# A change to a kernel

A Trainium2 kernel in raw Bass. Each change is traced through the code before it is run; then its result is given, and at the end why.

## The inputs

From the reference program:

~~~python
D_MODEL = 1024
BATCH = 1
SEQ = 1024
DEPTH = 2
HEAD_DIM = 64
N_RET_HEADS = 6
N_GM_HEADS = 4
N_FOX_HEADS = 6
D_RET = N_RET_HEADS * HEAD_DIM
D_GM = N_GM_HEADS * HEAD_DIM
D_FOX = N_FOX_HEADS * HEAD_DIM
D_MIX = D_RET + D_GM + D_FOX
CHUNK = 128
D_FF = 2816
CONV_W = 3
ROPE_BASE = 10000.0
EPS = 1e-6
NEG_INF = -1e30
SPLIT_SIZES = (D_RET, D_RET, D_RET, D_RET, D_GM, D_GM, D_FOX, D_FOX, D_FOX, N_FOX_HEADS)
D_IN = sum(SPLIT_SIZES)
kernel_name = "hybrid_retention_gmlp_fox_block"
_drawn_inputs = setup_inputs
def setup_inputs(seed: int = 0) -> dict:
    key = jax.random.key(seed)
    ks = jax.random.split(key, 20)
    L, D = DEPTH, D_MODEL
    def nrm(k, shape, s):
        return jax.random.normal(k, shape, jnp.float32) * s
    return {
        "x": nrm(ks[0], (BATCH, SEQ, D), 1.0),
        "c": nrm(ks[1], (BATCH, D), 1.0),
        "ada_w": nrm(ks[2], (L, D, 6 * D), 0.5 * D ** -0.5),
        "ada_b": nrm(ks[3], (L, 6 * D), 0.02),
        "norm1_g": 1.0 + nrm(ks[4], (L, D), 0.02),
        "w_in": nrm(ks[5], (L, D, D_IN), D ** -0.5),
        "ret_norm_g": 1.0 + nrm(ks[6], (L, N_RET_HEADS, HEAD_DIM), 0.02),
        "gm_ln_g": 1.0 + nrm(ks[7], (L, D_GM), 0.02),
        "gm_ln_b": nrm(ks[8], (L, D_GM), 0.02),
        "gm_ws": nrm(ks[9], (L, N_GM_HEADS, CHUNK, CHUNK), CHUNK ** -0.5),
        "gm_bs": 1.0 + nrm(ks[10], (L, N_GM_HEADS, CHUNK), 0.02),
        "fox_qn_g": 1.0 + nrm(ks[11], (L, HEAD_DIM), 0.02),
        "fox_kn_g": 1.0 + nrm(ks[12], (L, HEAD_DIM), 0.02),
        "fox_bf": jax.random.uniform(ks[13], (L, N_FOX_HEADS), jnp.float32, 2.0, 6.0),
        "w_o": nrm(ks[14], (L, D_MIX, D), D_MIX ** -0.5),
        "norm2_g": 1.0 + nrm(ks[15], (L, D), 0.02),
        "w_up": nrm(ks[16], (L, D, 2 * D_FF), D ** -0.5),
        "conv_w": nrm(ks[17], (L, CONV_W, 2 * D_FF), CONV_W ** -0.5),
        "conv_b": nrm(ks[18], (L, 2 * D_FF), 0.02),
        "w_down": nrm(ks[19], (L, D_FF, D), D_FF ** -0.5),
    }
def setup_inputs(seed=0):
    import zlib
    import numpy as np
    out = dict(_drawn_inputs(seed))
    spreads = {}
    factors = {'norm1_g': 6.683,
     'ret_norm_g': 8.0,
     'gm_ln_g': 8.0,
     'gm_ln_b': 8.0,
     'gm_bs': 8.0,
     'fox_qn_g': 8.0,
     'fox_kn_g': 8.0,
     'norm2_g': 6.637,
     'conv_b': 7.145}
    for name, (base, spread) in spreads.items():
        noise = np.random.default_rng([zlib.crc32(name.encode()), seed]).standard_normal(out[name].shape)
        drawn = base * np.exp(spread * noise) if base else spread * noise
        out[name] = __import__('jax').numpy.asarray(drawn.astype(out[name].dtype))
    for name, factor in factors.items():
        out[name] = (out[name] * factor).astype(out[name].dtype)
    return out
~~~

## The kernel

This version passes the check below. Parts that the changes do not touch are left out, as marked.

~~~python
from contextlib import ExitStack
import concourse.bass as bass
from concourse import mybir
import numpy as np
F32 = mybir.dt.float32
F32R = mybir.dt.float32r
BF16 = mybir.dt.bfloat16
ALU = mybir.AluOpType
ACT = mybir.ActivationFunctionType
AX = mybir.AxisListType
P = 128
D = 1024
S = 1024
L = 2
KT = D // P
# ... lines 16 to 23 left out
GROUPS = (6, 5)
EPS = 1e-6
MROW, CROW = 96, 64
C3 = 3 * P
CV = DG + 6
MASK = -1e30
MIX_EARLY = (0, 1, 3, 4, 5, 6)
# ... lines 31 to 39 stand in the diff
            self.start[phase] = at
            at += trips * per_trip.get(phase, 0)
        self.head, at = at, 0
        for phase, trips in self.ROUND:
# ... lines 44 to 58 stand in the diff
        if self.n.get(phase, 0):
            v = v + trip * (self.n[phase] * self.unit)
        return v + (base * self.unit + (self.unit == 1))
def units():
    return [(h, g, j, max(0, j - 4 * g) * P) for h in range(2) for g in range(2) for j in range(4 * g + 4)]
def build(nc, t):
    ctx = ExitStack()
    with ctx:
        base = (nc.sbuf_base + 63) // 64 * 64
        top = [base]
        def at(name, shape, dt, offset):
            return nc.alloc_sbuf_tensor_at(name, shape, dt, offset=offset)
        def put(name, shape, dt=F32):
            size = int(np.prod(shape[1:])) * (2 if dt == BF16 else 4)
            o = top[0]
            top[0] = o + (size + 31) // 32 * 32
            return at(name, shape, dt, o)
        hhi = put("hhi", [P, KT, S], F32R)
        hlo_at = top[0]
        hlo = put("hlo", [P, KT, S], F32R)
        mixr = at("mixr", [P, KT, S], F32, hlo_at)
        WCOL = KT * C3
        whi_at, wlo_at = [], []
        whi, wlo, wraw = [], [], []
# ... lines 83 to 104 left out
        qdec = put("qdec", [P, PAIRS, P])
        kdec = put("kdec", [P, PAIRS, 2])
# ... lines 107 to 113 stand in the diff
        rg = put("rg", [P, PAIRS])
        fg = put("fg", [DH, 2])
# ... lines 116 to 120 left out
        fss = put("fss", [P, 32])
# ... lines 122 to 125 left out
        g_at = top[0]
# ... lines 127 to 130 left out
        e_at = top[0]
# ... lines 132 to 159 left out
        rkT = at("rkT", [P, S], F32, e_at + 28672)
        sil = at("sil", [P, S], F32, e_at + 32768)
# ... lines 162 to 183 stand in the diff
            dict(gm=3, pair=22, wo=4, **updn),
            dict(gm=2, pair=11),
# ... lines 186 to 189 left out
        free = [Tally(sem(f"free{b}"), **n) for b, n in enumerate([
            dict(gm=5, pair=10, wo=4, **updn),
            dict(gm=5, pair=9),
            dict(gm=3, pair=22, wo=4, **updn),
            dict(gm=2, pair=11),
            dict(gm=3, pair=21, **dn),
# ... lines 196 to 199 left out
        w_raw = [Tally(sem("w_raw0"), 16, gm=1, pair=1, wo=2, **blocks),
                 Tally(sem("w_raw1"), 16, gm=1, pair=1, wo=1, **blocks)]
        w_hi = [Tally(sem("w_hi0"), gm=4, pair=4, wo=8, **blocks), Tally(sem("w_hi1"), gm=4, pair=4, wo=4, **blocks)]
        w_lo = [Tally(sem("w_lo0"), gm=4, pair=4, wo=8, **blocks), Tally(sem("w_lo1"), gm=4, pair=4, wo=4, **blocks)]
# ... lines 204 to 216 stand in the diff
        fg_scaled = Tally(sem("fg_scaled"), gm=1)
        prep = Tally(sem("prep"), norm1=9)
# ... lines 219 to 242 left out
        r_sq = Tally(sem("r_sq"), pair=1)
        r_rs = Tally(sem("r_rs"), pair=1)
        r_mix = Tally(sem("r_mix"), pair=2)
        st_half = Tally(sem("st_half"), pair=7)
        mix_in = Tally(sem("mix_in"), 16, last=6)
        y_lin = Tally(sem("y_lin"), upA=2, upB=2)
        y_cv = Tally(sem("y_cv"), upA=2, upB=2)
        y_silu = Tally(sem("y_silu"), upA=1, upB=1)
# ... lines 251 to 261 stand in the diff
            for tally in tallies:
                eng.sem_inc(tally.sem, 1)
        def own(eng):
            eng.sem_inc(passed[eng.engine], 1)
        def banks(lead):
# ... lines 267 to 288 stand in the diff
            for k, name in enumerate(("ident", "ones", "bones", "cos", "sin", "decay", "qdec", "kdec", "cdec")):
                dst = dict(ident=ident, ones=ones, bones=bones, cos=cos, sin=sin, decay=decay, qdec=qdec,
                           kdec=kdec, cdec=cdec)[name]
# ... lines 292 to 305 stand in the diff
                sp.wait_ge(full[6].sem, full[6].at(n1))
                own(sp)
                sp.dma_start(chunk(wraw[1], DG, KT), t["w_gu"][l]).then_inc(w_raw[1].sem, 16)
# ... lines 309 to 330 left out
                last = (l, "last")
                sp.wait_ge(full[6].sem, full[6].at(last, 1))
                own(sp)
                sp.wait_ge(mix_out.sem, mix_out.at(last))
                own(sp)
                sp.wait_ge(f_out.sem, f_out.at(last))
# ... lines 337 to 348 stand in the diff
                            sp.wait_ge(full[2 * b].sem, full[2 * b].at(pos))
                            own(sp)
                            sp.wait_ge(full[4 + 2 * b].sem, full[4 + 2 * b].at(pos))
                            own(sp)
                            sp.dma_start(chunk(wraw[b], P, KT), t["w_up"][l, f, b]).then_inc(w_raw[b].sem, 16)
                    def down(pos, n, o, following):
                        for b in range(2):
                            sp.wait_ge(full[2 * b].sem, full[2 * b].at(pos))
                            own(sp)
# ... lines 358 to 371 stand in the diff
                               base=0, pattern=[[-1, P]], channel_multiplier=1).then_inc(mask_set, 1)
            pool.affine_select(out=maskT.ap(), in_=maskT.ap(), compare_op=ALU.is_ge, fill=MASK,
                               base=0, pattern=[[1, P]], channel_multiplier=-1).then_inc(mask_set, 1)
            with pool.Fori(0, L) as l:
                n1 = (l, "norm1")
# ... lines 377 to 423 left out
                def pair(pos, p, last):
# ... lines 425 to 441 left out
                    pool.dma_start(mixd[bass.ds(p, 1)].rearrange("a p s -> p (a s)"), ry.ap()).then_inc(mix_out.sem, 16)
                with pool.Fori(0, PAIRS - 1) as p:
# ... lines 444 to 453 stand in the diff
            own(pool)
            pool.dma_start(t["out"], x.ap()).then_inc(out_done, 16)
            pool.wait_ge(out_done, 16)
        @block.tensor
        def _(pe):
# ... lines 459 to 483 left out
            def norm(pos, acc, sq):
                pe.wait_ge(free[6].sem, free[6].at(pos))
                pe.wait_ge(free[7].sem, free[7].at(pos))
                pe.wait_ge(acc_step.sem, acc_step.at(pos))
                for s in range(2):
                    pe.matmul(ps[:, 6 + s, :], ones.ap(), acc[:, s * HALF:(s + 1) * HALF], start=True, stop=False)
                pe.wait_ge(sq_done.sem, sq_done.at(pos))
                for s in range(2):
                    mm = pe.matmul(ps[:, 6 + s, :], ones.ap(), sq[1][:, s * HALF:(s + 1) * HALF], start=False, stop=True)
                mm.then_inc(full[6].sem, 1)
# ... lines 494 to 496 left out
            with pe.Fori(0, L) as l:
# ... lines 498 to 501 left out
                    pe.wait_ge(h_lo.sem, h_lo.at((l, "norm1"), k + 1))
# ... lines 503 to 544 left out
                    pe.wait_ge(prep.sem, prep.at((l, "norm1"), 9))
# ... lines 546 to 652 left out
                for o in range(KT):
                    lead = 2 * (o % 2)
                    b, c, first, cols = ((0, o, 0, C3), (1, o - 3, 0, C3), (0, o - 6, 4, 2 * P))[o // 3]
                    pe.wait_ge(free[lead].sem, free[lead].at(wo, o // 2))
                    if o % 3 == 0:
                        pe.wait_ge(w_lo[b].sem, w_lo[b].at(wo, first + 4))
                    def ready(k):
                        pe.wait_ge(h_lo.sem, h_lo.at(wo, MIX_ORDER.index(k) + 1))
# ... lines 661 to 675 stand in the diff
                                    features(*w[b], part=(k,), done=(k == KT - 1))
                    def down(pos, n, o, following):
                        for b in range(2):
# ... lines 679 to 686 stand in the diff
        @block.scalar
        def _(act):
            def split_hi(b, pos, pieces, size, k=0, raw=0):
                act.wait_ge(w_raw[b].sem, w_raw[b].at(pos, raw + 1))
                n = size // pieces
                for i in range(pieces):
                    act.copy(whi[b][:, i * n:(i + 1) * n], wraw[b][:, i * n:(i + 1) * n]).then_inc(w_hi[b].sem, 1)
            def norm(pos, shift, before_stats):
                before_stats()
                act.wait_ge(full[6].sem, full[6].at(pos, 1))
                act.activation(rstd.ap(), banks(6), ACT.Ln, scale=1.0 / D, bias=epsc.ap()).then_inc(free[6].sem, 1)
                act.wait_ge(free[6].sem, free[6].at(pos, 1))
                act.activation(rstd.ap(), rstd.ap(), ACT.Exp, scale=-0.5).then_inc(rstd_done.sem, 1)
                for k in range(KT):
                    act.wait_ge(h_full.sem, h_full.at(pos, k + 1))
# ... lines 702 to 710 stand in the diff
                if k >= 2:
                    act.wait_ge(acc_step.sem, k + 1)
# ... lines 713 to 719 stand in the diff
                for i in range(TT):
# ... lines 721 to 741 left out
                def pair(pos, following, last):
                    act.wait_ge(wg_raw.sem, wg_raw.at(pos, 1))
                    act.copy(wghi.ap(), wgraw.ap()).then_inc(wg_hi.sem, 1)
                    act.wait_ge(prep.sem, prep.at((l, "norm1"), 9))
# ... lines 746 to 771 left out
                    for u, (h, g, j, t0) in enumerate(units()):
                        b = 2 + u % 4
                        seen[b] += 1
# ... lines 775 to 792 stand in the diff
                    act.activation(rsq.ap(), banks(0), ACT.Square).then_inc(r_sq.sem, 1)
                    act.copy(ry.ap(), banks(0)).then_inc(free[0].sem, 1)
# ... lines 795 to 800 left out
                wo = (l, "wo")
# ... lines 802 to 807 stand in the diff
                        act.wait_ge(acc_step.sem, acc_step.at(wo, o))
# ... lines 809 to 849 stand in the diff
                n = size // pieces
                for i in range(pieces):
                    dve.wait_ge(w_hi[b].sem, w_hi[b].at(pos, k + i + 1))
                    c = slice(i * n, (i + 1) * n)
                    dve.tensor_tensor(wlo[b][:, c], wraw[b][:, c], whi[b][:, c].bitcast(F32), ALU.subtract)\
                        .then_inc(w_lo[b].sem, 1)
# ... lines 856 to 869 left out
            def add_squares(acc, slot, step_pos, k, sq_pos, n):
                dve.wait_ge(sq_done.sem, sq_done.at(sq_pos, n))
                dve.wait_ge(acc_step.sem, acc_step.at(step_pos, k - 1))
# ... lines 873 to 898 stand in the diff
                dve.wait_ge(acc_step.sem, k + 2)
                dve.tensor_tensor(acc1.ap(), acc1.ap(), sq1[k % 2].ap(), ALU.add).then_inc(acc_step.sem, 1)
            with dve.Fori(0, L) as l:
# ... lines 902 to 909 stand in the diff
                for i in range(TT):
# ... lines 911 to 948 left out
                def pair(pos, p, following, last):
                    dve.wait_ge(wg_hi.sem, wg_hi.at(pos, 1))
                    dve.tensor_tensor(wglo.ap(), wgraw.ap(), wghi[:, :].bitcast(F32), ALU.subtract).then_inc(wg_lo.sem, 1)
                    dve.wait_ge(prep.sem, prep.at((l, "norm1"), 9))
# ... lines 953 to 998 left out
                    for h in range(2):
                        dve.tensor_scalar(kd[:, :, h * DH:(h + 1) * DH], rot[:, :, 2 + h, :],
# ... lines 1001 to 1006 stand in the diff
                        dve.wait_ge(pv_done.sem, pv_done.at(pos, done))
                        bank = 6 + g if h == 0 else g
                        if n:
                            before = (free[6].sem, free[6].at(pos, 2)), (free[7].sem, free[7].at(pos, 1)), \
                                (free[0].sem, free[0].at(pos, 9))
                            dve.wait_ge(*before[n - 1])
                        dve.reciprocal(rden.ap(), ps[DH:P, bank, :]).then_inc(den_inv.sem, 1)
# ... lines 1014 to 1022 stand in the diff
                    for n in range(TT):
                        dve.wait_ge(y_done.sem, y_done.at(pos, max(0, n - 1)))
                        dve.tensor_tensor(qd[n % 2].ap(), rqT[:, n * P:(n + 1) * P], qp, ALU.mult).then_inc(qd_done.sem, 1)
# ... lines 1026 to 1071 left out
                for o in range(KT):
                    lead = 2 * (o % 2)
                    dve.wait_ge(full[lead].sem, full[lead].at(wo, o // 2 + 1))
                    dve.scalar_tensor_tensor(x[:, o, :], banks(lead), mcol[:, 16 + o:17 + o], x[:, o, :], ALU.mult, ALU.add)\
                        .then_inc(free[lead].sem, 1)
                    if o == 4:
# ... lines 1078 to 1108 stand in the diff
                            xo = x[:, bass.ds(2 * o + b, 1), :].rearrange("p a s -> p (a s)")
                            dve.wait_ge(free[4 + 2 * b].sem, free[4 + 2 * b].at(pos))
# ... lines 1111 to 1124 stand in the diff
    inv = f(10000.0) ** (-np.arange(half, dtype=f) / f(half))
    ang = np.arange(S, dtype=f)[:, None] * inv[None, :]
# ... lines 1127 to 1142 left out
def layout(v):
    c = np.ascontiguousarray
    cols = lambda a: c(a.reshape(L, -1, P).transpose(2, 0, 1))
# ... lines 1146 to 1154 left out
    wo = v["w_o"]
# ... lines 1156 to 1159 left out
        mix.append(parts(np.concatenate([qr[:, :, s], kr[:, :, s], vr[:, :, s]], axis=2)))
    mix += [parts(wo[:, :, 0:C3]), parts(wo[:, :, C3:2 * C3])]
# ... lines 1162 to 1171 stand in the diff
        w_gate=c(np.stack([parts(gr[:, :, p * P:(p + 1) * P]) for p in range(PAIRS)], axis=1)),
        w_o2=parts(wo[:, :, 2 * C3:]),
# ... lines 1174 to 1195 left out
~~~

## The check

Each version is built for the chip and then run in the instruction-level simulator with its race detector on. The run must end, and the outputs must be finite and agree with the reference within bounds. A version can fail by a data race, a semaphore race, a deadlock, NaN or inf, wrong values, a read of memory that it has not written, or a refusal by the build. The simulator fills memory that was never written with NaN and refuses most reads of bytes that still belong to an earlier tile.

## Change 1, to the kernel above

~~~diff
--- before.py
+++ after.py
@@ -31,9 +31,11 @@
 MIX_ORDER = (*MIX_EARLY, 7, 2)
 class Tally:
     ORDER = (("norm1", 1), ("gm", 1), ("pair", PAIRS - 1), ("last", 1), ("wo", 1), ("norm2", 1))
-    ROUND = (("upA", GROUPS[0]), ("dnA", KT // 2), ("upB", GROUPS[1]), ("dnB", KT // 2))
-    def __init__(self, sem, unit=1, before=0, **per_trip):
+    ROUND = (("upF", 1), ("upA", GROUPS[0] - 1), ("dnA", KT // 2), ("upB", GROUPS[1]), ("dnB", KT // 2))
+    def __init__(self, sem, unit=1, before=0, rounds=2, **per_trip):
         per_trip.setdefault("last", per_trip.get("pair", 0))
+        per_trip.setdefault("upF", per_trip.get("upA", 0))
+        self.rounds = rounds
         self.sem, self.n, self.unit, self.before = sem, per_trip, unit, before
         self.start, at = {}, 0
         for phase, trips in self.ORDER:
@@ -44,15 +46,15 @@
             self.start[phase] = at
             at += trips * per_trip.get(phase, 0)
         self.round = at
-        self.layer = self.head + 2 * self.round
+        self.layer = self.head + rounds * self.round
     def at(self, pos, k=0):
         l, phase = pos[0], pos[1]
         base = self.start[phase] + k + self.before
         v = l * (self.layer * self.unit)
-        if phase in ("upA", "dnA", "upB", "dnB"):
+        if phase in ("upF", "upA", "dnA", "upB", "dnB"):
             base += self.head
-            if self.round:
-                v = v + pos[2] * (self.round * self.unit)
+            if self.rounds == 2:
+                base += pos[2] * self.round
             trip = pos[3]
         else:
             trip = pos[2] if len(pos) > 2 else 0
@@ -107,7 +109,11 @@
         cdec = put("cdec", [P, PAIRS])
         maskb = put("maskb", [P, S], BF16)
         maskT = put("maskT", [P, P])
-        mod = put("mod", [P, L, 48])
+        dots = put("dots", [P, 48])
+        dot = put("dot", [P, 2])
+        adab = put("adab", [P, L, 48])
+        n1g = put("n1g", [P, L, KT])
+        n2g = put("n2g", [P, L, KT])
         mcol = put("mcol", [P, 48])
         cw = put("cw", [P, FT, 2, 3])
         cb = put("cb", [P, FT, 2])
@@ -162,22 +168,23 @@
         qd = [at(f"qd{i}", [P, P], F32, e_at + 18432 + 512 * i) for i in range(2)]
         end = e_at + 36864
         fmix = at("fmix", [P, S], F32, end)
-        sc = [at(f"sc{i}", [P, 2 * P], F32, end + 4096 + 1024 * i) for i in range(2)]
+        sc = [at(f"sc{i}", [P, 2 * P], F32, o) for i, o in enumerate((e_at + 19456, end + 4096))]
         mrow = at("mrow", [16, P], F32, end + 4096)
-        assert end + 6144 <= nc.sbuf_usable_end, (end + 6144, nc.sbuf_usable_end)
+        assert end + 5120 <= nc.sbuf_usable_end, (end + 5120, nc.sbuf_usable_end)
         condb = at("condb", [P, D], F32, e_at)
-        adat = [at(f"adat{i}", [P, D], F32, e_at + 4096 * (i + 1)) for i in range(8)]
-        adab = at("adab", [P, L, 48], F32, wlo_at[0])
-        n1g = at("n1g", [P, L, KT], F32, wlo_at[0] + 512)
-        n2g = at("n2g", [P, L, KT], F32, wlo_at[0] + 1024)
+        adat = [at(f"adat{i}", [P, D], F32, e_at + 4096 * (i + 1)) for i in range(4)]
+        condo = at("condo", [P, D], F32, g_at)
+        adao = [at(f"adao{i}", [P, D], F32, o) for i, o in enumerate((g_at + 4096, *(e_at + 24576 + 4096 * i for i in range(3))))]
+        condm = at("condm", [P, D], F32, whi_at[0] + 8192)
+        adam = [at(f"adam{i}", [P, D], F32, wlo_at[i] + 4096) for i in range(2)]
         ps = ctx.enter_context(nc.psum_tensor("ps", [P, 8, HALF], F32))
         xs = nc.dram_tensor("xs", [KT, P, S], F32, kind="Internal").ap()
         mixd = nc.dram_tensor("mixd", [KT, P, S], F32, kind="Internal").ap()
         cumd = nc.dram_tensor("cumd", [6, S], F32, kind="Internal").ap()
         def sem(name):
             return ctx.enter_context(nc.semaphore(name))
-        updn = dict(upA=1, upB=1)
-        dn = dict(dnA=1, dnB=1)
+        updn = dict(upF=0, upA=1, upB=1)
+        dn = dict(upF=1, dnA=1, dnB=1)
         full = [Tally(sem(f"full{b}"), **n) for b, n in enumerate([
             dict(gm=5, pair=8, wo=4, **updn),
             dict(gm=5, pair=8),
@@ -204,13 +211,18 @@
         wg_raw = Tally(sem("wg_raw"), 16, pair=1)
         wg_hi = Tally(sem("wg_hi"), pair=1)
         wg_lo = Tally(sem("wg_lo"), pair=1)
-        sq_done = Tally(sem("sq_done"), before=8, wo=8, dnB=2)
-        acc_step = Tally(sem("acc_step"), before=8, wo=8, dnB=2)
+        sq_done = Tally(sem("sq_done"), before=8, rounds=1, wo=8, dnB=2)
+        acc_step = Tally(sem("acc_step"), before=8, rounds=1, wo=8, dnB=2)
         rstd_done = Tally(sem("rstd_done"), norm1=1, norm2=1)
         h_full = Tally(sem("h_full"), norm1=8, norm2=8)
         h_hi = Tally(sem("h_hi"), norm1=8, norm2=8, wo=8)
         h_lo = Tally(sem("h_lo"), norm1=8, norm2=8, wo=8)
-        mod_ready = Tally(sem("mod_ready"), norm1=1)
+        c_in = Tally(sem("c_in"), 16, before=1, wo=1, norm2=1)
+        cond_done = Tally(sem("cond_done"), before=1, wo=1, norm2=1)
+        ada_in = [Tally(sem(f"ada_in{i}"), 16, before=6, wo=6, dnA=int(i < 2), dnB=int(i == 1)) for i in range(4)]
+        ada_dot = Tally(sem("ada_dot"), before=24, wo=24, dnA=2, dnB=1)
+        dot_kept = Tally(sem("dot_kept"), dnA=2, dnB=1)
+        mod_ready = Tally(sem("mod_ready"), norm1=2, wo=2)
         x_saved = Tally(sem("x_saved"), 16, norm1=8)
         x_back = Tally(sem("x_back"), 16, wo=8)
         par_in = Tally(sem("par_in"), 16, norm1=9)
@@ -251,11 +263,9 @@
         g_full = Tally(sem("g_full"), upA=1, upB=1)
         g_hi = Tally(sem("g_hi"), upA=1, upB=1)
         g_lo = Tally(sem("g_lo"), upA=1, upB=1)
-        const_in, x_in, c_in, cond_done = sem("const_in"), sem("x_in"), sem("c_in"), sem("cond_done")
-        ada_in = [sem(f"ada_in{i}") for i in range(4)]
-        ada_dot, mod_fix, once, mask_zero, mask_set, out_done = (
-            sem(n) for n in ("ada_dot", "mod_fix", "once", "mask_zero", "mask_set", "out_done"))
-        NCONST = 11
+        const_in, x_in, once, mask_zero, mask_set, out_done = (
+            sem(n) for n in ("const_in", "x_in", "once", "mask_zero", "mask_set", "out_done"))
+        NCONST = 12
         passed = {e: sem(f"passed_{e.name}") for e in (mybir.EngineType.Pool, mybir.EngineType.SP, mybir.EngineType.PE,
                                                        mybir.EngineType.DVE)}
         def start_at_one(eng, *tallies):
@@ -267,22 +277,22 @@
             return ps[:, lead:lead + 2, :].rearrange("p b c -> p (b c)")
         def chunk(buf, cols, k):
             return buf[:, 0:k * cols].rearrange("p (k c) -> p k c", k=k)
-        def mlp_phases(eng, l, j, up, down, first=None, between=None):
-            if first is not None:
-                first(l, j)
+        def mlp_phases(eng, l, j, up, down, between=None):
             for n, (phase_up, phase_dn) in enumerate((("upA", "dnA"), ("upB", "dnB"))):
                 g = GROUPS[n]
                 if n == 0:
-                    up((l, phase_up, j, 0), n, 0, (l, phase_up, j, 1))
+                    up((l, "upF", j, 0), n, 0, (l, "upA", j, 0))
                 with eng.Fori(1 - n, g - 1) as i:
-                    up((l, phase_up, j, i), n, i, (l, phase_up, j, i + 1))
-                up((l, phase_up, j, g - 1), n, g - 1, (l, phase_dn, j, 0))
-                if between is not None and n == 1:
-                    between(l, j)
+                    up((l, phase_up, j, i + (n - 1)), n, i, (l, phase_up, j, i + n))
+                up((l, phase_up, j, g - 2 + n), n, g - 1, (l, phase_dn, j, 0))
+                if between is not None and n == 1 and j == 1:
+                    between(l)
                 with eng.Fori(0, KT // 2 - 1) as o:
                     down((l, phase_dn, j, o), n, o, (l, phase_dn, j, o + 1))
                 o = KT // 2 - 1
-                down((l, phase_dn, j, o), n, o, (l, "upB", j, 0) if n == 0 else None)
+                down((l, phase_dn, j, o), n, o, (l, "upB", j, 0) if n == 0 else (l, "upF", 1, 0) if j == 0 else None)
+        def ada_tile_of(j, n, o, i):
+            return 12 * j + (2 * o + i if n == 0 else 8 + o)
         block = ctx.enter_context(nc.Block())
         @block.sync
         def _(sp):
@@ -292,14 +302,15 @@
                 sp.dma_start(dst.ap(), t[name]).then_inc(const_in, 16)
             sp.dma_start(n1g.ap(), t["norm1_g"]).then_inc(const_in, 16)
             sp.dma_start(n2g.ap(), t["norm2_g"]).then_inc(const_in, 16)
-            for n in range(48 * L):
+            sp.dma_start(adab.ap(), t["ada_b"]).then_inc(const_in, 16)
+            for n in range(24):
                 if n >= 4:
-                    sp.wait_ge(ada_dot, n - 3)
-                sp.dma_start(adat[n % 4].ap(), t["ada_w"][n // 48, (n % 48) * P:(n % 48 + 1) * P, :])\
-                    .then_inc(ada_in[n % 4], 16)
-            sp.wait_ge(mod_fix, 4)
+                    sp.wait_ge(ada_dot.sem, n - 2)
+                sp.dma_start(adat[n % 4].ap(), t["ada_next"][L - 1, n]).then_inc(ada_in[n % 4].sem, 16)
             with sp.Fori(0, L) as l:
                 n1 = (l, "norm1")
+                sp.wait_ge(ada_dot.sem, ada_dot.at(n1))
+                own(sp)
                 sp.wait_ge(full[4].sem, full[4].at(n1))
                 own(sp)
                 sp.dma_start(chunk(wraw[0], CV, KT), t["w_gv"][l]).then_inc(w_raw[0].sem, 16)
@@ -337,12 +348,20 @@
                 own(sp)
                 for k in MIX_EARLY:
                     sp.dma_start(mixr[:, k, :], mixd[k]).then_inc(mix_in.sem, 16)
-                sp.wait_ge(full[0].sem, full[0].at(pos, 2))
+                sp.wait_ge(r_mix.sem, r_mix.at(pos))
                 own(sp)
-                sp.dma_start(chunk(wraw[0], 2 * P, KT), t["w_o2"][l]).then_inc(w_raw[0].sem, 16)
+                for n in range(24):
+                    if n >= 4:
+                        sp.wait_ge(ada_dot.sem, ada_dot.at(pos, n - 3))
+                        own(sp)
+                    sp.dma_start(adao[n % 4].ap(), t["ada_rest"][l, n]).then_inc(ada_in[n % 4].sem, 16)
+                    if n == 9:
+                        sp.wait_ge(full[0].sem, full[0].at(pos, 2))
+                        own(sp)
+                        sp.dma_start(chunk(wraw[0], 2 * P, KT), t["w_o2"][l]).then_inc(w_raw[0].sem, 16)
                 sp.wait_ge(full[2].sem, full[2].at((l, "norm2")))
                 own(sp)
-                with sp.Fori(0, 2) as j:
+                for j in range(2):
                     def up(pos, n, i, following):
                         f = j * sum(GROUPS) + n * GROUPS[0] + i
                         for b in range(2):
@@ -358,14 +377,17 @@
                             sp.wait_ge(full[4 + 2 * b].sem, full[4 + 2 * b].at(pos))
                             own(sp)
                             sp.dma_start(chunk(wraw[b], P, GROUPS[n]), t[("w_dnA", "w_dnB")[n]][l, j, 2 * o + b]).then_inc(w_raw[b].sem, 16)
+                        sp.wait_ge(ada_dot.sem, ada_dot.at(pos))
+                        own(sp)
+                        for i in range(n, 2):
+                            sp.dma_start(adam[i].ap(), t["ada_next"][l, ada_tile_of(j, n, o, i)]).then_inc(ada_in[i].sem, 16)
                     mlp_phases(sp, l, j, up, down)
         @block.gpsimd
         def _(pool):
             start_at_one(pool, prep, ws_mask)
             pool.memset(maskb.ap(), 0.0).then_inc(mask_zero, 1)
             pool.memset(maskT.ap(), 0.0).then_inc(mask_zero, 1)
-            pool.dma_start(condb.ap(), t["c"].partition_broadcast(P)).then_inc(c_in, 16)
-            pool.dma_start(adab.ap(), t["ada_b"]).then_inc(c_in, 16)
+            pool.dma_start(condb.ap(), t["c"].partition_broadcast(P)).then_inc(c_in.sem, 16)
             pool.dma_start(x.ap(), t["x"]).then_inc(x_in, 16)
             pool.wait_ge(mask_zero, 2)
             pool.affine_select(out=maskb[:, S - P:S], in_=maskb[:, S - P:S], compare_op=ALU.is_ge, fill=MASK,
@@ -444,10 +466,16 @@
                     pair((l, "pair", p), p, False)
                 pair((l, "last"), PAIRS - 1, True)
                 wo = (l, "wo")
+                pool.wait_ge(full[6].sem, full[6].at(wo))
+                own(pool)
+                pool.dma_start(condo.ap(), t["c"].partition_broadcast(P)).then_inc(c_in.sem, 16)
                 pool.wait_ge(pv_done.sem, pv_done.at(wo))
                 own(pool)
                 for k in range(KT):
                     pool.dma_start(x[:, k, :], xs[k]).then_inc(x_back.sem, 16)
+                pool.wait_ge(full[0].sem, full[0].at(wo, 2))
+                own(pool)
+                pool.dma_start(condm.ap(), t["c"].partition_broadcast(P)).then_inc(c_in.sem, 16)
             end = (L, "norm1")
             pool.wait_ge(free[4].sem, free[4].at(end))
             pool.wait_ge(free[6].sem, free[6].at(end))
@@ -661,15 +689,16 @@
                     features(lead, chunk(whi[b], cols, KT)[:, :, c * P:(c + 1) * P],
                              chunk(wlo[b], cols, KT)[:, :, c * P:(c + 1) * P], hhi, hlo, MIX_ORDER, ready if o == 0 else None)
                 norm((l, "norm2"), acc2, sq2)
-                with pe.Fori(0, 2) as j:
+                for j in range(2):
                     def up(pos, n, i, following):
-                        w = [(2 * b, chunk(whi[b], P, KT), chunk(wlo[b], P, KT), hhi, hlo, range(KT)) for b in range(2)]
+                        lead = 4 if pos[1] == "upF" else 0
+                        w = [(lead + 2 * b, chunk(whi[b], P, KT), chunk(wlo[b], P, KT), hhi, hlo, range(KT)) for b in range(2)]
                         for b in range(2):
                             pe.wait_ge(w_lo[b].sem, w_lo[b].at(pos, 1))
-                            pe.wait_ge(free[2 * b].sem, free[2 * b].at(pos))
-                            if not (n == 0 and isinstance(i, int) and i == 0):
+                            pe.wait_ge(free[lead + 2 * b].sem, free[lead + 2 * b].at(pos))
+                            if lead == 0:
                                 features(*w[b])
-                        if n == 0 and isinstance(i, int) and i == 0:
+                        if lead:
                             for k in range(KT):
                                 pe.wait_ge(h_lo.sem, h_lo.at((l, "norm2"), k + 1))
                                 for b in range(2):
@@ -679,8 +708,7 @@
                             pe.wait_ge(w_lo[b].sem, w_lo[b].at(pos, 1))
                             pe.wait_ge(free[4 + 2 * b].sem, free[4 + 2 * b].at(pos))
                             def ready(k):
-                                g_pos = (pos[0], ("upA", "upB")[n], pos[2], k)
-                                pe.wait_ge(g_lo.sem, g_lo.at(g_pos, 1))
+                                pe.wait_ge(g_lo.sem, g_lo.at((l, ("upF", "upB")[n], j, 0), k + 1))
                             features(4 + 2 * b, chunk(whi[b], P, GROUPS[n]), chunk(wlo[b], P, GROUPS[n]), ghi, glo,
                                      range(GROUPS[n]), ready if b == 0 else None)
                     mlp_phases(pe, l, j, up, down)
@@ -702,9 +730,9 @@
                     act.activation(hhi[:, k, :], hf[k % 2].ap(), ACT.Identity, bias=mcol[:, shift + k:shift + k + 1])\
                         .then_inc(h_hi.sem, 1)
             start_at_one(act, *w_hi, wg_hi, sq_done, rstd_done, h_hi, v_gelu, ln_rs, gate_s, fq_in, rq_in, f_sq, f_rs,
-                         r_sq, r_rs, y_lin, y_silu, g_hi)
-            act.wait_ge(c_in, 32)
-            act.activation(condb.ap(), condb.ap(), ACT.Silu).then_inc(cond_done, 1)
+                         r_sq, r_rs, y_lin, y_silu, g_hi, cond_done)
+            act.wait_ge(c_in.sem, 16)
+            act.activation(condb.ap(), condb.ap(), ACT.Silu).then_inc(cond_done.sem, 1)
             act.wait_ge(x_in, 16)
             act.wait_ge(once, 3)
             for k in range(KT):
@@ -713,7 +741,6 @@
                 act.activation(sq1[k % 2].ap(), x[:, k, :], ACT.Square).then_inc(sq_done.sem, 1)
             with act.Fori(0, L) as l:
                 n1 = (l, "norm1")
-                act.wait_ge(mod_fix, 4)
                 norm(n1, 0, lambda: split_hi(0, (l, "gm"), 4, KT * CV))
                 gm = (l, "gm")
                 split_hi(1, gm, 4, KT * DG)
@@ -775,18 +802,20 @@
                         act.wait_ge(full[b].sem, full[b].at(pos, seen[b]))
                         act.wait_ge(pv_done.sem, pv_done.at(pos, max(0, u - 3)))
                         act.activation(prob[:, u % 4, t0:HALF], ps[:, b, t0:HALF], ACT.Exp).then_inc(free[b].sem, 1)
-                        if u == 11:
-                            for b in range(2):
-                                split_hi(b, following, 4, KT * C3)
-                    if last:
-                        act.wait_ge(mix_in.sem, mix_in.at(pos, 6))
-                        for k in MIX_EARLY:
-                            act.copy(hhi[:, k, :], mixr[:, k, :]).then_inc(h_hi.sem, 1)
+                        if 4 <= u < 12:
+                            b, i = divmod(u - 4, 4)
+                            if i == 0:
+                                act.wait_ge(w_raw[b].sem, w_raw[b].at(following, 1))
+                            c = slice(i * KT * C3 // 4, (i + 1) * KT * C3 // 4)
+                            act.copy(whi[b][:, c], wraw[b][:, c]).then_inc(w_hi[b].sem, 1)
                     act.wait_ge(full[2].sem, full[2].at(pos, 17))
                     act.copy(rqT.ap(), banks(2)).then_inc(free[2].sem, 1)
                     act.wait_ge(full[4].sem, full[4].at(pos, 17))
                     act.mul(rkT.ap(), banks(4), DH ** -0.5).then_inc(free[4].sem, 1)
                     if last:
+                        act.wait_ge(mix_in.sem, mix_in.at(pos, 6))
+                        for k in MIX_EARLY:
+                            act.copy(hhi[:, k, :], mixr[:, k, :]).then_inc(h_hi.sem, 1)
                         act.wait_ge(free[1].sem, free[1].at(pos, 9))
                         act.copy(hhi[:, MIX_ORDER[6], :], fmix.ap()).then_inc(h_hi.sem, 1)
                     act.wait_ge(y_done.sem, y_done.at(pos, 8))
@@ -802,6 +831,8 @@
                 pair((l, "last"), wo, True)
                 act.wait_ge(r_mix.sem, r_mix.at(wo))
                 act.copy(hhi[:, MIX_ORDER[7], :], ry.ap()).then_inc(h_hi.sem, 1)
+                act.wait_ge(c_in.sem, c_in.at(wo, 1))
+                act.activation(condo.ap(), condo.ap(), ACT.Silu).then_inc(cond_done.sem, 1)
                 for o in range(KT):
                     act.wait_ge(free[2 * (o % 2)].sem, free[2 * (o % 2)].at(wo, o // 2 + 1))
                     if o >= 2:
@@ -809,41 +840,43 @@
                     act.activation(sq2[o % 2].ap(), x[:, o, :], ACT.Square).then_inc(sq_done.sem, 1)
                     if o == 3:
                         split_hi(0, wo, 4, KT * 2 * P, raw=1)
-                norm((l, "norm2"), 24, lambda: None)
+                norm((l, "norm2"), 24, lambda: [split_hi(b, (l, "upF", 0, 0), 1, KT * P) for b in range(2)])
+                act.wait_ge(c_in.sem, c_in.at((l, "norm2"), 1))
+                act.activation(condm.ap(), condm.ap(), ACT.Silu).then_inc(cond_done.sem, 1)
                 act.wait_ge(par_in.sem, par_in.at(n1, 9))
-                with act.Fori(0, 2) as j:
+                for j in range(2):
                     def split_block(b, pos):
                         if pos is not None:
-                            g = {"upA": KT, "upB": KT, "dnA": GROUPS[0], "dnB": GROUPS[1]}[pos[1]]
+                            g = {"upF": KT, "upA": KT, "upB": KT, "dnA": GROUPS[0], "dnB": GROUPS[1]}[pos[1]]
                             split_hi(b, pos, 1, g * P)
-                    def first(l, j):
-                        for b in range(2):
-                            split_block(b, (l, "upA", j, 0))
                     def up(pos, n, i, following):
                         f = j * sum(GROUPS) + n * GROUPS[0] + i
+                        lead = 4 if pos[1] == "upF" else 0
                         for b, y in enumerate((ya, yb)):
-                            act.wait_ge(full[2 * b].sem, full[2 * b].at(pos, 1))
+                            act.wait_ge(full[lead + 2 * b].sem, full[lead + 2 * b].at(pos, 1))
                             if b == 0:
                                 act.wait_ge(g_lo.sem, g_lo.at(pos))
-                            act.activation(y.ap(), banks(2 * b), ACT.Identity, scale=cw[:, bass.ds(f, 1), b, 2:3].rearrange("p a b -> p (a b)"),
-                                           bias=cb[:, bass.ds(f, 1), b]).then_inc(y_lin.sem, 1)
-                            split_block(b, following)
+                            act.activation(y.ap(), banks(lead + 2 * b), ACT.Identity, bias=cb[:, bass.ds(f, 1), b],
+                                           scale=cw[:, bass.ds(f, 1), b, 2:3].rearrange("p a b -> p (a b)"))\
+                                .then_inc(y_lin.sem, 1)
                             if b == 0:
-                                act.wait_ge(free[0].sem, free[0].at(pos, 1))
+                                split_block(b, following)
+                                act.wait_ge(free[lead].sem, free[lead].at(pos, 1))
                                 act.activation(ya.ap(), ya.ap(), ACT.Silu).then_inc(y_silu.sem, 1)
                         act.wait_ge(g_full.sem, g_full.at(pos, 1))
                         act.copy(ghi[:, bass.ds(i, 1), :].rearrange("p a s -> p (a s)"), ya.ap()).then_inc(g_hi.sem, 1)
+                        split_block(1, following)
                     def down(pos, n, o, following):
                         for b in range(2):
                             if following is not None:
                                 act.wait_ge(full[4 + 2 * b].sem, full[4 + 2 * b].at(pos, 1))
                                 split_block(b, following)
-                        for b in range(2 * n):
+                        for b in range(2 * n * j):
                             act.wait_ge(free[4 + 2 * b].sem, free[4 + 2 * b].at(pos, 1))
                             act.wait_ge(acc_step.sem, acc_step.at(pos, b))
                             act.activation(sq1[b].ap(), x[:, bass.ds(2 * o + b, 1), :].rearrange("p a s -> p (a s)"),
                                            ACT.Square).then_inc(sq_done.sem, 1)
-                    mlp_phases(act, l, j, up, down, first)
+                    mlp_phases(act, l, j, up, down)
         @block.vector
         def _(dve):
             def split_lo(b, pos, pieces, size, k=0):
@@ -873,26 +906,19 @@
                 dve.tensor_tensor(acc.ap(), acc.ap(), slot.ap(), ALU.add).then_inc(acc_step.sem, 1)
             start_at_one(dve, *free, *w_lo, wg_lo, acc_step, h_full, h_lo, mod_ready, fg_scaled, ln_step, gate_v, f_ss, f_norm,
                          neg_max, den_inv, rot_step, qd_done, r_mix, st_half, y_cv, g_full, g_lo)
+            start_at_one(dve, ada_dot, dot_kept)
             dve.memset(epsc.ap(), EPS).then_inc(once, 1)
             dve.memset(state[0].ap(), 0.0).then_inc(once, 1)
             dve.memset(state[1].ap(), 0.0).then_inc(once, 1)
-            dve.wait_ge(cond_done, 1)
-            for n in range(48 * L):
-                dve.wait_ge(ada_in[n % 4], 16 * (n // 4 + 1))
+            dve.memset(fss.ap(), 0.0).then_inc(once, 1)
+            dve.wait_ge(cond_done.sem, 2)
+            for n in range(24):
+                dve.wait_ge(ada_in[n % 4].sem, 16 * (n // 4 + 1))
                 dve.tensor_tensor_reduce(adat[n % 4].ap(), adat[n % 4].ap(), condb.ap(), 1.0, 0.0, ALU.mult, ALU.add,
-                                         mod[:, n // 48, n % 48:n % 48 + 1]).then_inc(ada_dot, 1)
-            dve.wait_ge(ada_dot, 48 * L)
-            dve.wait_ge(c_in, 32)
+                                         dots[:, n:n + 1]).then_inc(ada_dot.sem, 1)
             dve.wait_ge(const_in, 16 * NCONST)
-            dve.tensor_tensor(mod.ap(), mod.ap(), adab.ap(), ALU.add).then_inc(mod_fix, 1)
-            dve.wait_ge(mod_fix, 1)
-            for n, g in ((0, n1g), (1, n2g)):
-                c = slice(24 * n + 8, 24 * n + 16)
-                dve.scalar_tensor_tensor(mod[:, :, c], mod[:, :, c], 1.0, g.ap(), ALU.add, ALU.mult).then_inc(mod_fix, 1)
-            dve.wait_ge(mod_fix, 3)
-            dve.memset(fss.ap(), 0.0).then_inc(mod_fix, 1)
-            dve.wait_ge(mod_fix, 4)
-            dve.wait_ge(mask_set, 1)
+            dve.wait_ge(ada_dot.sem, 25)
+            dve.wait_ge(mask_set, 2)
             dve.memset(acc1.ap(), 0.0).then_inc(acc_step.sem, 1)
             for k in range(KT - 1):
                 dve.wait_ge(sq_done.sem, k + 2)
@@ -902,8 +928,14 @@
                 n1 = (l, "norm1")
                 dve.wait_ge(free[4].sem, free[4].at(n1))
                 dve.wait_ge(free[6].sem, free[6].at(n1))
-                dve.tensor_copy(mcol.ap(), mod[:, bass.ds(l, 1), :].rearrange("p a c -> p (a c)")).then_inc(mod_ready.sem, 1)
+                dve.wait_ge(dot_kept.sem, dot_kept.at(n1))
+                dve.tensor_tensor(mcol[:, 0:24], dots[:, 0:24], adab[:, bass.ds(l, 1), 0:24].rearrange("p a c -> p (a c)"),
+                                  ALU.add).then_inc(mod_ready.sem, 1)
                 dve.wait_ge(mod_ready.sem, mod_ready.at(n1, 1))
+                dve.scalar_tensor_tensor(mcol[:, 8:16], mcol[:, 8:16], 1.0,
+                                         n1g[:, bass.ds(l, 1), :].rearrange("p a c -> p (a c)"), ALU.add, ALU.mult)\
+                    .then_inc(mod_ready.sem, 1)
+                dve.wait_ge(mod_ready.sem, mod_ready.at(n1, 2))
                 norm(n1, 0, 8, lambda: split_lo(0, (l, "gm"), 4, KT * CV))
                 gm = (l, "gm")
                 split_lo(1, gm, 4, KT * DG)
@@ -1001,6 +1033,8 @@
                                           kdec[:, bass.ds(p, 1), h:h + 1].rearrange("p a b -> p (a b)"), DH ** -0.5,
                                           ALU.mult, ALU.mult).then_inc(rot_step.sem, 1)
                     dve.wait_ge(rot_step.sem, rot_step.at(pos, 8))
+                    for b in range(2):
+                        split_lo(b, following, 4, KT * C3)
                     done = 0
                     for n, (h, g) in enumerate(((0, 0), (0, 1), (1, 0), (1, 1))):
                         done += 4 * g + 4
@@ -1014,9 +1048,6 @@
                         dve.wait_ge(den_inv.sem, den_inv.at(pos, n + 1))
                         dve.tensor_tensor(fmix[h * DH:(h + 1) * DH, g * HALF:(g + 1) * HALF], ps[0:DH, bank, :], rden.ap(),
                                           ALU.mult).then_inc(free[bank].sem, 1)
-                        if n == 1:
-                            for b in range(2):
-                                split_lo(b, following, 4, KT * C3)
                     dp = decay[:, bass.ds(p, 1), :].rearrange("p a c -> p (a c)")
                     qp = qdec[:, bass.ds(p, 1), :].rearrange("p a c -> p (a c)")
                     dve.wait_ge(free[2].sem, free[2].at(pos, 17))
@@ -1078,31 +1109,48 @@
                         split_lo(0, wo, 4, KT * 2 * P, k=4)
                     if o > 0:
                         add_squares(acc2, sq2[(o - 1) % 2], wo, o + 1, wo, o)
-                norm((l, "norm2"), 24, 32, lambda: None)
-                with dve.Fori(0, 2) as j:
+                    if o == 0:
+                        dve.wait_ge(cond_done.sem, cond_done.at(wo, 1))
+                    for n in range(4 * o, min(4 * o + 4, 24)):
+                        dve.wait_ge(ada_in[n % 4].sem, ada_in[n % 4].at(wo, n // 4 + 1))
+                        dve.tensor_tensor_reduce(adao[n % 4].ap(), adao[n % 4].ap(), condo.ap(), 1.0, 0.0, ALU.mult, ALU.add,
+                                                 dots[:, 24 + n:25 + n]).then_inc(ada_dot.sem, 1)
+                    if o == 6:
+                        dve.wait_ge(ada_dot.sem, ada_dot.at(wo, 24))
+                        dve.tensor_tensor(mcol[:, 24:48], dots[:, 24:48],
+                                          adab[:, bass.ds(l, 1), 24:48].rearrange("p a c -> p (a c)"), ALU.add)\
+                            .then_inc(mod_ready.sem, 1)
+                        dve.wait_ge(mod_ready.sem, mod_ready.at(wo, 1))
+                        dve.scalar_tensor_tensor(mcol[:, 32:40], mcol[:, 32:40], 1.0,
+                                                 n2g[:, bass.ds(l, 1), :].rearrange("p a c -> p (a c)"), ALU.add, ALU.mult)\
+                            .then_inc(mod_ready.sem, 1)
+                dve.wait_ge(mod_ready.sem, mod_ready.at(wo, 2))
+                norm((l, "norm2"), 24, 32, lambda: [split_lo(b, (l, "upF", 0, 0), 1, KT * P) for b in range(2)])
+                for j in range(2):
                     def split_block(b, pos):
                         if pos is not None:
-                            g = {"upA": KT, "upB": KT, "dnA": GROUPS[0], "dnB": GROUPS[1]}[pos[1]]
+                            g = {"upF": KT, "upA": KT, "upB": KT, "dnA": GROUPS[0], "dnB": GROUPS[1]}[pos[1]]
                             split_lo(b, pos, 1, g * P)
-                    def first(l, j):
-                        for b in range(2):
-                            split_block(b, (l, "upA", j, 0))
                     def up(pos, n, i, following):
                         f = j * sum(GROUPS) + n * GROUPS[0] + i
+                        lead = 4 if pos[1] == "upF" else 0
                         for b, y in enumerate((ya, yb)):
                             dve.wait_ge(y_lin.sem, y_lin.at(pos, b + 1))
-                            dve.scalar_tensor_tensor(y[:, 1:S], banks(2 * b)[:, 0:S - 1], cw[:, bass.ds(f, 1), b, 1:2].rearrange("p a b -> p (a b)"),
-                                                     y[:, 1:S], ALU.mult, ALU.add).then_inc(y_cv.sem, 1)
-                            dve.wait_ge(y_cv.sem, y_cv.at(pos, b + 1))
-                            dve.scalar_tensor_tensor(y[:, 2:S], banks(2 * b)[:, 0:S - 2], cw[:, bass.ds(f, 1), b, 0:1].rearrange("p a b -> p (a b)"),
-                                                     y[:, 2:S], ALU.mult, ALU.add).then_inc(free[2 * b].sem, 1)
-                            split_block(b, following)
+                            for tap in (1, 2):
+                                w = cw[:, bass.ds(f, 1), b, 2 - tap:3 - tap].rearrange("p a b -> p (a b)")
+                                dve.scalar_tensor_tensor(y[:, tap:S], banks(lead + 2 * b)[:, 0:S - tap], w, y[:, tap:S],
+                                                         ALU.mult, ALU.add).then_inc((y_cv, free[lead + 2 * b])[tap - 1].sem, 1)
+                                if tap == 1:
+                                    dve.wait_ge(y_cv.sem, y_cv.at(pos, b + 1))
+                            if b == 0:
+                                split_block(b, following)
                         dve.wait_ge(y_silu.sem, y_silu.at(pos, 1))
-                        dve.wait_ge(free[2].sem, free[2].at(pos, 1))
+                        dve.wait_ge(free[lead + 2].sem, free[lead + 2].at(pos, 1))
                         dve.tensor_tensor(ya.ap(), ya.ap(), yb.ap(), ALU.mult).then_inc(g_full.sem, 1)
                         dve.wait_ge(g_hi.sem, g_hi.at(pos, 1))
                         dve.tensor_tensor(glo[:, bass.ds(i, 1), :].rearrange("p a s -> p (a s)"), ya.ap(),
                                           ghi[:, bass.ds(i, 1), :].rearrange("p a s -> p (a s)").bitcast(F32), ALU.subtract).then_inc(g_lo.sem, 1)
+                        split_block(1, following)
                     def down(pos, n, o, following):
                         for b in range(2):
                             dve.wait_ge(full[4 + 2 * b].sem, full[4 + 2 * b].at(pos, 1))
@@ -1111,14 +1159,24 @@
                             dve.scalar_tensor_tensor(xo, banks(4 + 2 * b), mcol[:, bass.ds(2 * o + (40 + b), 1)], xo,
                                                      ALU.mult, ALU.add).then_inc(free[4 + 2 * b].sem, 1)
                             split_block(b, following)
-                        if n == 1:
+                        if j == 0 and n == 0 and isinstance(o, int) is False:
+                            dve.wait_ge(cond_done.sem, cond_done.at((l, "norm2"), 1))
+                        for i in range(n, 2):
+                            dve.wait_ge(ada_in[i].sem, ada_in[i].at(pos, 1))
+                            dve.wait_ge(dot_kept.sem, dot_kept.at(pos, i - n))
+                            dve.tensor_tensor_reduce(adam[i].ap(), adam[i].ap(), condm.ap(), 1.0, 0.0, ALU.mult, ALU.add,
+                                                     dot[:, i:i + 1]).then_inc(ada_dot.sem, 1)
+                            dve.wait_ge(ada_dot.sem, ada_dot.at(pos, i - n + 1))
+                            dve.tensor_copy(dots[:, bass.ds(ada_tile_of(j, n, o, i), 1)], dot[:, i:i + 1])\
+                                .then_inc(dot_kept.sem, 1)
+                        if n * j == 1:
                             add_squares(acc1, sq1[0], pos, 2, pos, 1)
                             if following is not None:
                                 add_squares(acc1, sq1[1], pos, 3, pos, 2)
-                    def between(l, j):
+                    def between(l):
                         dve.wait_ge(g_lo.sem, g_lo.at((l, "upB", j, GROUPS[1] - 1), 1))
                         dve.memset(acc1.ap(), 0.0).then_inc(acc_step.sem, 1)
-                    mlp_phases(dve, l, j, up, down, first, between)
+                    mlp_phases(dve, l, j, up, down, between)
 def tables():
     f = np.float32
     half = DH // 2
@@ -1162,10 +1220,11 @@
     up = v["w_up"].reshape(L, KT, P, 2, FT, P).transpose(0, 4, 3, 2, 1, 5)
     down = v["w_down"].reshape(L, 2, sum(GROUPS), P, KT, P)
     down = down.transpose(0, 1, 4, 3, 2, 5)
+    ada = v["ada_w"].transpose(0, 2, 1).reshape(L, 48, P, D)
     return dict(
         x=c(v["x"][0].T.reshape(KT, P, S).transpose(1, 0, 2)),
         c=c(v["c"][0]),
-        ada_w=c(v["ada_w"].transpose(0, 2, 1)), ada_b=cols(v["ada_b"]),
+        ada_next=c(np.roll(ada[:, :24], -1, axis=0)), ada_rest=c(ada[:, 24:]), ada_b=cols(v["ada_b"]),
         norm1_g=cols(v["norm1_g"]), norm2_g=cols(v["norm2_g"]),
         w_gv=parts(np.concatenate([vg, ff], axis=2)), w_gu=parts(ug),
         w_mix=c(np.stack(mix, axis=1)),
~~~

### Trace

1. Hunks in order.
- `Tally`: new phase `upF`, a `rounds` argument, and `upA` cut to 5 trips.
- Constants: `mod` becomes `dots`, `dot`, `adab`, `n1g`, `n2g`.
- Aliases: `sc[0]` moves, `adat` drops to 4 tiles, and `condo`, `adao`, `condm`, `adam` are new.
- Tallies: `updn`/`dn` get `upF`; `c_in`, `cond_done`, `ada_in`, `ada_dot` become tallies; `dot_kept` is new; `mod_ready` is widened.
- `mlp_phases`: j is unrolled and the trips are renumbered.
- SP: 24 ada loads up front, 24 in `wo`, 24 in the down phases.
- Pool: `condo` and `condm` loads on `c_in`.
- PE: `upF` goes to banks 4 to 7.
- ACT: hi splits in quarters, mix copies later, two SiLUs.
- DVE: lo splits earlier, dots in `wo` and in down, `mcol` built in two halves.
- Host: `ada_next` is rolled by one layer.

2. Trip numbering. For n=0, `Fori(1, 5)` gives i=1..4 with trips 0..3, and the closing call has trip 4, so `upF` plus five `upA` trips make 6. For n=1, `Fori(0, 4)` gives trips 0..3 and then 4. `following` is i+n, one past the trip. `g_lo.at((l,"upF",j,0), k+1)` spans contiguous single counts, so k=0..5 is right.

3. Does `upF` on banks 4 to 7 collide with the norm2 statistics in 6 and 7? PE waits for `free[lead + 2*b].at(pos)`, whose base includes the norm2 count if it is tallied as before. ACT and DVE use the same lead. `updn` sets `upF=0` and `dn` sets `upF=1`, matching the increments. The `full[4..7]` entries are left out.

4. `rounds=1` for `sq_done` and `acc_step`. Squares now run only for `2*n*j` = 2, giving 4 trips × 2 = 8. DVE gives one memset plus seven adds = 8. `at` adds no round when `rounds` is 1. This balances.

5. Prologue. `ada_dot` starts at 1, so `n - 2` at n=4 asks for 2, which is one dot done. `cond_done` 2 is the initial 1 plus the SiLU. After 24 dots it reads 25, which DVE waits for. `ada_in` reaches 96 each, matching `before=6`. `NCONST` rises to 12: nine tables, two gains and `adab`. `mask_set` 2 matches two selects.

6. `wo` dots. DVE does 4 per o for o=0..5, 24 in all. Load n waits for `n - 3` dots. Load 9 needs 6, reached in DVE's o=1. SP then waits for `full[0].at(wo, 2)`, the o=2 product, which needs only the o=0 evacuation. DVE at o=2 needs loads 8..11, issued after that. There is no cycle. At o=6, `mcol[:, 24:48]` is written while `mcol[:, 16+o]` is read at other columns.

7. Down dots. Tile indices for j=0 are 0..7 then 8..11, and for j=1 12..23. Each adds one to its `ada_in`; `ada_in[1]` serves `dnB`. `dot_kept.at(pos, i - n)` orders the reuse of `dot`, and SP waits for `ada_dot.at(pos)` before overwriting `adam`. `ada_dot` grows by 24 + 16 + 8 = 48 per layer, matching. The roll places layer 1's tiles at index 0, and `L - 1` holds layer 0's.

8. `condm` sits at bytes 8192 to 12288 of `whi[0]`. The first `w_o` block fills 8*384*4 = 12288 bytes and is read for o=0..2. The pool waits for `full[0].at(wo, 2)`, which is o=2's completion, and the Trainium skill says matmuls complete in order. `w_o2` uses 8192 bytes and MLP blocks 4096. `w_gv` takes 8*CV*4, with CV = 262 if DG is 256, or 8384 bytes. That overlaps `condm` by 192 bytes. SP's `ada_dot.at(n1)` wait before that load closes it, because the split follows `w_raw`. `adam` at `wlo + 4096` is closed by `full[2].at((l, "norm2"))` and the same chain.

9. Shared `c_in`. `condo` is issued first and `condm` after `full[0].at(wo, 2)`, with ACT waiting for 32 and then 48. Can `condm`'s increments meet the 32 wait? The o=2 product depends on DVE's o=0 evacuation, which precedes the `cond_done` wait. So no semaphore orders ACT's wait before `condm`. The Trainium skill's DMA page warns that two DMAs in flight on one semaphore can fill each other's count. Between them lie eight x loads, whose data the o=0 evacuation needs, the final output products and three `wo` products, many microseconds behind a 512 KiB load from the same queue. A violating schedule is remote, but this trace does not exclude it.

10. Pair phase. DVE's `split_lo` now precedes all evacuations and waits for ACT's units 4 to 11. The four outputs use banks 6, 7, 0 and 1, so PE reaches unit 11 with none evacuated. No deadlock follows. Splitting at u=4 instead of 11 rests on `w_raw`; SP's guarding wait for it is left out.

11. MLP split of block 1 after `g_hi`/`g_lo`: `full[lead + 2]` was already awaited, so PE has finished `whi[1]`. The next `up` needs both `w_lo`, and both arrive without needing it.

12. Space: the new constants take 192+32+384+64+64 = 736 bytes against 384. The tail shrinks by 1024, so it fits. `adao[1..3]` cover `rkT` and `sil`, and SP's `r_mix` wait stands before them. `condo` at `g_at` follows `full[6].at(wo)`; that layout is left out, as is what else uses `sc[0]`'s new bytes.

13. `fss` is now cleared without its own wait. DVE later waits for 24 dots issued after it on a queue that is FIFO, and consumers come after that.

14. Weighing: counts, bank leads and aliases agree. The riskiest new access is `condm` over `whi[0]`, closed by `full[0].at(wo, 2)` and `ada_dot.at(n1)`. The remaining doubt is the shared `c_in`, a possible semaphore race. The forecast is a pass with that reservation.

Verdict before the run: it passes the check (chance of passing: 62 in 100).

### Result

The version passed the check.

## Why change 1 passed

A near version failed with a data race:

~~~text
RaceCondition: Single-core race (core 0)
WRITE(wraw1_57) without proper synchronization with prior op WRITE(adam1_154) that updates ada_in1 to 448, but this WRITE only waited on ada_in1 >= 432. Both are SDMA packets (numbered per (queue, engine) ring, over the whole run, in the order their producers registered them): prior is packets on HWDGE queue of SP (qSPDynamicHW) engines 0,1,2,3,4,5,6,7,8,9,10,11,12,13,14,15 (#179 on engine 0); current is packets on HWDGE queue of SP (qSPDynamicHW) engines 0,1,2,3,4,5,6,7,8,9,10,11,12,13,14,15 (#181 on engine 0): same ring (engine 0), but no packet from #179 up to (not including) #181 carries D [cut]
[cut]
~~~

From that version to this one:

~~~diff
--- before.py
+++ after.py
@@ -310,4 +310,6 @@
             with sp.Fori(0, L) as l:
                 n1 = (l, "norm1")
+                sp.wait_ge(ada_dot.sem, ada_dot.at(n1))
+                own(sp)
                 sp.wait_ge(full[4].sem, full[4].at(n1))
                 own(sp)
~~~

The easiest place to break is the layer boundary. In the last `dnB` trip SP loads `adam[1]`, and only DVE's dot consumes it. SP then starts the next layer with `w_gv` and `w_gu`. `full[4].at(n1)` and `full[6].at(n1)` count only the earlier matmuls, and those do not wait for that ada load.

`adam[1]` sits at `wlo_at[1] + 4096`. The message shows that `wraw1` covers those bytes; that aliasing is in left-out lines. MLP blocks take at most 4096 bytes and stay below it, but `w_gu` takes 8*256*4 = 8192.

The message fits: `ada_in1` reaches 16*(6+6+8+8) = 448 at the end of layer 0, while SP had learned only 432, through the `ada_dot.at(pos)` wait before the last load. The added `sp.wait_ge(ada_dot.sem, ada_dot.at(n1))` asks for 25 + 48 = 73 in layer 1, the last dot, which itself waited for 448. It also protects `condm` from the `w_gv` split, 8384 bytes against a start of 8192.

The rule comes from the message and from the DMA page of the Trainium skill: the same queue does not order a DMA's write after an earlier DMA's write, a completion wait does. The kernel before the change had no `adam` tiles to protect here.

The trace in hindsight. The forecast was right. Step 8 decided it by naming `ada_dot.at(n1)`, though it worked out the `condm` overlap and left the failing pair, `w_gu` over `adam[1]`, to "the same chain". Step 12 is false in "`adao[1..3]` cover `rkT` and `sil`": `adao[2]` and `adao[3]` do, while `adao[1]` covers `e_at` + 24576 to 28672, whose owner is left out. Step 6 is false in "needs loads 8..11, issued after that": the wait for `full[0].at(pos, 2)` stands after load 9, so loads 8 and 9 are issued before it and only 10 and 11 after; that there is no cycle still holds. The shared `c_in` doubt of step 9 is also in the passing version; the checker did not report it, and a chip was not run. Steps 3, 10 and 12 rested partly on left-out lines.

To carry over. When tiles that SP loads by DMA borrow the upper part of a weight buffer inside a loop, check the first larger load after the loop: SP needs a wait that covers the last borrowed load, since a count of matmuls that do not wait for that load does not cover it, and a shared queue does not either.
